# A change to a kernel

A Trainium2 kernel in raw Bass. Each change is traced through the code before it is run; then its result is given, and at the end why.

## The inputs

From the reference program:

~~~python
D_MODEL = 1024
BATCH = 1
SEQ = 512
DEPTH = 1
SSD_EXPAND = 2
D_INNER = SSD_EXPAND * D_MODEL
SSD_HEAD_DIM = 64
SSD_HEADS = D_INNER // SSD_HEAD_DIM
SSD_GROUPS = 8
SSD_STATE = 128
SSD_CONV = 5
SSD_CHUNK = 128
CONV_DIM = D_INNER + 2 * SSD_GROUPS * SSD_STATE
ATTN_HEAD_DIM = 64
ATTN_Q_HEADS = D_MODEL // ATTN_HEAD_DIM
ATTN_KV_HEADS = 4
ATTN_WIDTH = ATTN_Q_HEADS * ATTN_HEAD_DIM
KV_WIDTH = ATTN_KV_HEADS * ATTN_HEAD_DIM
WINDOW = 128
BLOCK = 128
N_BUCKETS = 32
MAX_DISTANCE = 128
D_FF = 4 * D_MODEL
EPS = 1e-6
IN_SPLITS = (D_INNER, CONV_DIM, 2 * SSD_HEADS, ATTN_WIDTH, KV_WIDTH, KV_WIDTH, 2 * D_MODEL)
N_IN = sum(IN_SPLITS)
N_MEM = 256
MIX_WIDTH = D_MODEL
M_HEADS = 4
M_WIDTH = MIX_WIDTH // 2
M_DV = M_WIDTH // M_HEADS
M_DK = M_DV // 2
CONV_K = 4
CHUNK = 64
F_BIAS_LO = 3.0
F_BIAS_HI = 6.0
A_HEADS = 4
A_DV = 128
A_WIDTH = A_HEADS * A_DV
Q_LORA = 256
KV_LORA = 128
NOPE_DIM = 128
ROPE_DIM = 64
A_QK = NOPE_DIM + ROPE_DIM
ROPE_THETA = 10000.0
X_HEADS = 4
def setup_inputs(seed=0):
    out = dict(first_inputs(seed))
    for name, value in second_inputs(seed + 1).items():
        if name != "x":
            out[name + "_2"] = value
    return out
def setup_inputs(seed=0):
    import zlib
    import numpy as np
    out = dict(_drawn_inputs(seed))
    spreads = {}
    factors = {'d_skip': 2.787,
     'attn_sink': 8.0,
     'norm_mix_g_2': 4.614,
     'conv_b_2': 7.895,
     'b_igate_2': 64.0,
     'm_out_g_2': 8.0,
     'cq_norm_g_2': 8.0,
     'ckv_norm_g_2': 6.325,
     'qk_norm_q_2': 8.0,
     'qk_norm_k_2': 8.0,
     'a_out_g_2': 7.409,
     'norm_x_g_2': 8.0,
     'norm_mem_g_2': 8.0,
     'xq_norm_g_2': 8.0,
     'xk_norm_g_2': 8.0,
     'norm_ffn_g_2': 4.51}
    for name, (base, spread) in spreads.items():
        noise = np.random.default_rng([zlib.crc32(name.encode()), seed]).standard_normal(out[name].shape)
        drawn = base * np.exp(spread * noise) if base else spread * noise
        out[name] = __import__('jax').numpy.asarray(drawn.astype(out[name].dtype))
    for name, factor in factors.items():
        out[name] = (out[name] * factor).astype(out[name].dtype)
    return out
~~~

## The kernel

This version passes the check below. Parts that the changes do not touch are left out, as marked.

~~~python
from contextlib import ExitStack
import numpy as np
import concourse.bass as bass
from concourse import mybir
F32 = mybir.dt.float32
F32R = mybir.dt.float32r
I32 = mybir.dt.int32
ALU = mybir.AluOpType
ACT = mybir.ActivationFunctionType
AX = mybir.AxisListType
P = 128
S = 512
T = S // P
# ... lines 14 to 17 left out
D_INNER, GROUPS, STATE, HEADS, HD = 2048, 8, 128, 32, 64
R = HEADS // GROUPS
# ... lines 20 to 38 left out
def build_program(nc, io, out):
    ctx = ExitStack()
    with ctx:
# ... lines 42 to 44 left out
        def sem(name):
            if name not in semaphores:
                semaphores[name] = ctx.enter_context(nc.semaphore(name))
            return semaphores[name]
# ... lines 49 to 53 left out
        with nc.sbuf_tensor("a_free_hi", [P, 16, S], F32) as a_free_hi, nc.sbuf_tensor("a_free_lo", [P, 16, S], F32) as a_free_lo:
# ... lines 55 to 59 left out
        banks = [ctx.enter_context(nc.psum_tensor(f"bank{i}", [P, 512], F32)) for i in range(8)]
# ... lines 61 to 71 left out
        small = sb("small", [P, 128])
# ... lines 73 to 76 left out
        def A(off, n):
            return arena[:, off:off + n]
# ... lines 79 to 156 left out
        def cols_act(act, first, last, bank):
            act.wait_ge(col_turned, 1 if first == 0 else 2)
            for i in range(first, last):
                n = col_tile_rows(i)
                act.activation(cols[:, i * P:i * P + n], bank[:, (i - first) * P:(i - first) * P + n], ACT.Copy)
# ... lines 162 to 238 left out
        L_gate_m = [Linear(1, DB, 256, [0, 128], column_panels(w_in2, 1024, 1))]
        L_ukv = Linear(1, 1, 1024, [0] * 2 * T, lambda i: rows_of(io["w_ukv_2"][0]))
        L_gate_m.append(Linear(1, DB, 256, [0, 128], column_panels(w_in2, 1280, 1)))
# ... lines 242 to 278 left out
        def dve_link(ins):
            steps["dve"] += 1
            ins.then_inc(dve_steps, 1)
            nc.vector.wait_ge(dve_steps, steps["dve"])
        def counted(semaphore, before):
            return lambda k: (semaphore, before + k + 1)
        def pe_panel(pe, L, i, j0, X, koff=0, ntok=S, only=None, ready=None, ks=None):
# ... lines 286 to 291 left out
            for j, off in enumerate(L.offs):
                if only is not None and j != only:
# ... lines 294 to 324 left out
        def pe_panel_with_root(pe, L, i):
            pe_panel(pe, L, i, i, h_x, only=0)
            root_sum_pe(pe)
            pe_panel(pe, L, i, i, h_x, only=1, ks=range(0, 4))
            root_row_pe(pe)
            pe_panel(pe, L, i, i, h_x, only=1, ks=range(4, DB))
        def pe_panel_tokens(pe, L, i, j0, X, only=None, width=None):
            xh, xl = X
            slot = (L.p0 + j0) % 2
            width = width or L.w
            pe.wait_ge(split_ready, L.p0 + i + 1)
            for j in range(T // 2):
                if only is not None and j != only:
                    continue
                blk = L.b0 + i * L.nb + j
                pe.wait_ge(acc_free, blk - 3)
                for t in range(2):
                    tok = slice((2 * j + t) * P, (2 * j + t + 1) * P)
                    for k in range(L.kb):
                        wh, wl = (w[:, slot, k * width:(k + 1) * width] for w in (w_hi, w_lo))
                        for n, (a, b) in enumerate(((xh, wh), (xl, wh), (xh, wl))):
                            mm = pe.matmul(banks[blk % 4][:, t * width:(t + 1) * width], a[:, k, tok], b,
                                           start=(k == 0 and n == 0), stop=(k == L.kb - 1 and n == 2))
                mm.then_inc(acc_ready, 1)
# ... lines 349 to 367 left out
        h_x = (h_hi, h_lo)
# ... lines 369 to 383 left out
        def act_to_features(act, dst, d0, nb, gain, tiles, ring=banks[4:8], first=0):
            for b in range(first, nb):
# ... lines 386 to 388 left out
                scale = gain(b) if gain else 1.0
                act.activation(dst[0][:, d0 + b, 0:tiles * P], ring[b % len(ring)][:, 0:tiles * P], ACT.Copy,
                               scale=scale).then_inc(tp_hi, 1)
        def dve_to_features(dve, dst, d0, nb, gain, tiles, ring=banks[4:8], first=0):
            for b in range(first, nb):
# ... lines 394 to 399 left out
                if gain:
                    ins = dve.scalar_tensor_tensor(lo, src, gain(b), hi, ALU.mult, ALU.subtract)
                else:
                    ins = dve.tensor_tensor(lo, src, hi, ALU.subtract)
# ... lines 404 to 407 left out
        ss, var, rstd = small[:, 0:16], small[:, 16:32], small[:, 32:48]
        def act_row_stats(act, pieces, n, landed=None):
            c = rs_n["act"]
            rs_n["act"] += 1
            for i, (src, scratch) in enumerate(pieces):
                if landed:
                    act.wait_ge(landed[i], 16)
                act.activation(scratch, src, ACT.Square, accum_out=ss[:, i:i + 1])
# ... lines 416 to 418 left out
        def dve_row_stats(dve, n, width, per=1):
# ... lines 420 to 422 left out
            src = ss[:, 0:n]
            if per > 1:
                dve_link(dve.tensor_reduce(var[:, 0:n], ss[:, 0:n * per].rearrange("p (n k) -> p n k", k=per), AX.X, ALU.add))
# ... lines 426 to 433 left out
        nx_sq, nx_acc, nx_sum, nx_root, nx_hi, nx_lo, nx_add = (sem(f"nx_{k}") for k in ("sq", "acc", "sum", "root", "hi", "lo", "add"))
# ... lines 435 to 440 left out
        nx_n = {k: 0 for k in ("sq", "acc", "sum", "root", "rooted", "hd")}
# ... lines 442 to 472 left out
        def root_act(act):
            nx_n["root"] += 1
            act.wait_ge(nx_sum, nx_n["root"])
            act.activation(nstat, banks[4][:, 0:T], ACT.Sqrt, scale=1.0 / D, bias=eps_col).then_inc(nx_root, 1)
# ... lines 477 to 488 left out
        NORM_ROW = {"mix2": a_free_lo[:, 14, :], "norm_x": A(3072, 512)}
        RROW = NORM_ROW["mix2"]
        def unscaled_act(act, gain, ready, dst=h_x, slow=False):
            for b in range(DB):
                act.wait_ge(*ready(b))
                act.activation(dst[0][:, b, :], xT[:, b, :], ACT.Copy, scale=colv(gain, b)).then_inc(nx_hi, 1)
# ... lines 495 to 501 left out
            else:
                nx_n["root"] += 1
        def unscaled_dve(dve, gain, b, dst=h_x):
            dve.wait_ge(nx_hi, nx_n["hd"] + 1)
            nx_n["hd"] += 1
            dve.scalar_tensor_tensor(dst[1][:, b, :], xT[:, b, :], colv(gain, b), dst[0][:, b, :].bitcast(F32), ALU.mult, ALU.subtract).then_inc(nx_lo, 1)
# ... lines 508 to 542 left out
        XSQUARE = a_free_hi[:, 0:8, :].rearrange("p (t b) s -> p t (b s)", t=T)
        x_landed = [sem(f"x_landed{t}") for t in range(T)]
        x_rstd, x_scaled = sem("x_rstd"), sem("x_scaled")
        def start_pe(pe):
            pe.wait_ge(x_scaled, T)
            for b in range(DB + 1):
                if b < DB:
                    pe_to_features(pe, XIN, T, b + 1, first=b)
                if b:
                    pe_panel(pe, L_dt, 0, 0, h_x, ready=counted(tp_free, 0), ks=range(b - 1, b))
# ... lines 553 to 555 left out
        def start_scale_act(act):
            act.wait_ge(x_rstd, 1)
            for t in range(2, T):
                act.activation(XIN[:, t, :], XIN[:, t, :], ACT.Copy, scale=rstd[:, t:t + 1]).then_inc(x_scaled, 1)
        def start_dve(dve):
# ... lines 561 to 565 left out
            dve_to_features(dve, h_x, 0, DB, gain_of("pre_mix"), T)
# ... lines 567 to 586 left out
        def act_evac(act, L, dst):
            for b in range(L.n * L.nb):
                act.wait_ge(acc_ready, L.b0 + b + 1)
                act.activation(dst(b), acc(L, b), ACT.Copy).then_inc(acc_free, 1)
# ... lines 591 to 595 left out
        CHD = A(o, 256).rearrange("p (n d h) -> p n d h", n=T, d=2); o += 256
# ... lines 597 to 617 left out
        def dt_stage_act(act):
            act.wait_ge(acc_ready, L_dt.b0 + 1)
            act.activation(dtT[0:64, :], acc(L_dt, 0, 0, 64), ACT.Copy).then_inc(acc_free, 1)
            act.activation(tmps[7][:, 0:64], colv("a_log", 0, 64), ACT.Exp).then_inc(dt_act, 1)
            act.wait_ge(dt_dve, 1)
            act.activation(tmps[2], tmps[1], ACT.Exp).then_inc(dt_act, 1)
# ... lines 624 to 626 left out
            act.activation(OUTD, banks[5][:, 0:256], ACT.Exp).then_inc(dt_act, 1)
            act.activation(STW, banks[5][:, 256:512], ACT.Exp).then_inc(dt_act, 1)
            total = banks[6][:, 0:256].rearrange("p (c d h) -> p c d h", c=T, d=2)
            act.activation(CHD[:, 1:3, 0, :], total[:, 1:3, 0, :], ACT.Exp)
            for n in (1, 2):
                act.activation(CHD[:, n, 1, :], total[:, chunk_of(1, n), 1, :], ACT.Exp)
# ... lines 633 to 641 left out
        def dt_stage_dve(dve):
# ... lines 643 to 660 left out
            dve.tensor_tensor(ADT_LO, ADT, rounded.bitcast(F32), ALU.subtract).then_inc(adt_split, 2)
# ... lines 662 to 677 left out
        last2 = [t[:, 14:16, :].rearrange("p b s -> p (b s)") for t in (a_free_hi, a_free_lo)]
# ... lines 679 to 694 left out
        def head(ap, d, c, g):
# ... lines 696 to 704 left out
        def conv_center_act(act, g, b):
# ... lines 706 to 708 left out
            act.activation(PB[g % 2][:, b, :], acc(L, j), ACT.Identity, scale=colv(f"conv_w{CONV // 2}", cb),
# ... lines 710 to 747 left out
        def tok_act(act, g, which):
            x_ = XTOK[g % 2]
            dsts = (btok, x_[:, :, 0:128], x_[:, :, 128:256])
            for n in which:
                b, bank = TOK[n]
                act.wait_ge(gt_ready, 3 * g + n + 1)
                act.activation(dsts[n], banks[bank][:].rearrange(t_f, t=T), ACT.Copy).then_inc(gt_done, 1)
# ... lines 755 to 776 left out
        def states_dve(dve, g):
            for n in range(3):
# ... lines 779 to 784 left out
                kept = CHD[:, n, :, g * R:(g + 1) * R].unsqueeze(3).broadcast_to([P, 2, R, HD])
                d_h_f = "p d (h f) -> p d h f"
                dve_link(dve.tensor_tensor(both_states(n).rearrange(d_h_f, h=R), both_states(n - 1).rearrange(d_h_f, h=R), kept, ALU.mult))
# ... lines 788 to 824 left out
        def chunk_act(act, g, c):
# ... lines 826 to 829 left out
            act.activation(EX, banks[4][:], ACT.Exp).then_inc(df_exp, 1)
# ... lines 831 to 886 left out
        gn_sum, gn_mean, gn_sqrt, gn_root = (sem(f"gn_{k}") for k in ("sum", "mean", "sqrt", "root"))
        def gnorm_act(act, g):
            act.wait_ge(y_done, 4 * g + 4)
            y, scratch = XTOK[g % 2], ZTOK[g % 2]
            for t in range(T):
                act.activation(scratch[:, t, :], y[:, t, :], ACT.Square, accum_out=ss[:, t:t + 1])
# ... lines 893 to 895 left out
            preload(act, ACT.Exp if g + 1 < GROUPS else ACT.Sigmoid)
            act.wait_ge(gn_root, g + 1)
            for t in range(T):
                ins = act.activation(y[:, t, :], y[:, t, :], ACT.Copy, scale=rstd[:, t:t + 1])
            ins.then_inc(rs_x, 1)
        def gnorm_dve(dve, g):
            dve.wait_ge(gn_sum, g + 1)
            dve.tensor_scalar(var[:, 0:T], ss[:, 0:T], 1.0 / 256, EPS, ALU.mult, ALU.add).then_inc(gn_mean, 1)
# ... lines 904 to 921 left out
        def ssd_block_pe(pe, g, b):
            if g < GROUPS:
                L, j = ssd_block(L_ssd[g], b)
                (pe_panel if b < 4 else pe_panel_tokens)(pe, L, 0, 0, h_x, only=j)
            else:
                pe_panel(pe, L_gate_ssd, b // 2, b // 2, h_x, only=b % 2)
# ... lines 928 to 948 left out
        HIGH_BY_ACT = list(range(L_ssd[1][1].p0, L_gate_ssd.p0)) + [L.p0 for L in (L_va, L_low, L_vb, *L_gate_m)]
        high_by_act = sem("high_by_act")
        def split_high_act(act, L, i=0):
# ... lines 952 to 954 left out
            act.activation(w_hi[:, slot, 0:size], raw[:, slot, 0:size], ACT.Copy).then_inc(high_by_act, 1)
        def ssd_stage_act(act):
# ... lines 957 to 962 left out
            for g in range(GROUPS):
# ... lines 964 to 968 left out
                preload(act, ACT.Sqrt if g else ACT.Exp)
                if g:
                    gnorm_act(act, g - 1)
                for c in range(T):
# ... lines 973 to 987 left out
                    if c + 1 < T:
                        preload(act, ACT.Exp)
# ... lines 990 to 1029 left out
        def ssd_out_act(act):
# ... lines 1031 to 1033 left out
            for b in range(DB):
                act.wait_ge(mt_ready, b + 1)
                act.activation(MEMT[:, b, :], banks[4 + b % 4][:, 0:N_MEM], ACT.Copy, scale=colv("norm_mem", b)).then_inc(mt_read, 1)
# ... lines 1037 to 1102 left out
        def attn_act(act, units, mem, hooks=None):
            n0 = at_base["act"]
            at_base["act"] += len(units)
            def probs(u):
# ... lines 1107 to 1111 left out
                act.activation(L, L, ACT.Exp, scale=-1.0, bias=stat[:, s:s + 1], accum_out=stat[:, s + 1:s + 2]).then_inc(at_p, 1)
            def copy(u):
# ... lines 1114 to 1118 left out
                act.activation(mem[1][n % 2][:, 0:w["n"]], turn_bank[:, 0:w["n"]], ACT.Copy).then_inc(at_c, 1)
# ... lines 1120 to 1125 left out
        def attn_dve(dve, units, mem, hooks=None):
            n0 = at_base["dve"]
            at_base["dve"] += len(units)
            def logits(u):
# ... lines 1130 to 1140 left out
                dve.tensor_tensor_reduce(L, score_bank[n % 2][:, 0:w["n"]], w["bias"], -w["scale"], w["low"], ALU.add, ALU.min,
# ... lines 1142 to 1168 left out
        def bias_act(act):
            act.wait_ge(br_ready, 1)
            act.activation(bias_row[0:16, :], banks[7][0:16, :], ACT.Copy, scale=8.0).then_inc(br_done, 1)
# ... lines 1172 to 1177 left out
        upper = [t[:, 8:16, :].rearrange("p b s -> p (b s)") for t in (a_free_hi, a_free_lo)]
# ... lines 1179 to 1189 left out
        def window_units():
            units = []
            for g in range(KV_HEADS):
                for r in range(REP):
                    h = g * REP + r
                    for n in range(T):
                        k0, k1 = max(0, n - 1) * P, min(T, n + 2) * P
                        j0 = k0 - (n - 1) * P
                        units.append(dict(
                            q=[(QS[g % 2][:, r, n * P:(n + 1) * P], KS[g % 2][:, part, k0:k1]) for part in range(2)],
                            n=k1 - k0, bias=BIAS[:, r, j0:j0 + k1 - k0], scale=HD ** -0.5, low=colv("neg_sink", h), sink=colv("neg_sink", h),
# ... lines 1201 to 1213 left out
        def window_pe(pe):
            pe_linear(pe, L_attn[0][0], h_x)
            pe_linear(pe, L_attn[0][1], h_x)
            window_v_pe(pe, 0)
            hooks = {}
            def parts(u, L, b=0):
                for n in range(DB // PART):
                    hooks[u + n] = [lambda n=n: pe_panel(pe, L, 0, 0, h_x, only=b, ks=range(n * PART, (n + 1) * PART))]
# ... lines 1222 to 1233 left out
            pe_panel(pe, L_gate_attn[DB - 1], 0, 0, h_x)
        def window_q_act(act, g, b):
            L = L_attn[g][0]
            act.wait_ge(acc_ready, L.b0 + b + 1)
            for i, rows in enumerate(HALVES):
                act.activation(QS[g % 2][rows, 2 * b + i, :], acc(L, b)[rows], ACT.Copy).then_inc(wq_hi, 1)
        def window_q_dve(dve, g, b):
# ... lines 1241 to 1243 left out
            for i, rows in enumerate(HALVES):
                q = QS[g % 2][:, 2 * b + i, :]
                ins = dve.tensor_tensor(q[HALVES[1 - i]], acc(L, b)[rows], q[rows].bitcast(F32), ALU.subtract)
            ins.then_inc(acc_free, 1)
        def window_kv_act(act, g):
            L = L_attn[g][1]
            act.wait_ge(acc_ready, L.b0 + 1)
            for rows in HALVES:
                act.activation(KS[g % 2][rows, 0, :], acc(L, 0, 0, 64), ACT.Copy)
            act.activation(VT[64:128, :], acc(L, 0, 64, 128), ACT.Copy).then_inc(wk_hi, 1)
        def window_k_dve(dve, g):
# ... lines 1255 to 1257 left out
            for rows in HALVES:
                ins = dve.tensor_tensor(KS[g % 2][rows, 1, :], acc(L, 0, 0, 64), KS[g % 2][0:64, 0, :].bitcast(F32), ALU.subtract)
            ins.then_inc(acc_free, 1)
        def window_v_act(act, g):
            L = L_attn[g][1]
            act.wait_ge(acc_ready, L.b0 + 2)
            act.activation(VTOK[g % 2], acc(L, 1)[:, 0:256].rearrange("p (t f) -> p t f", t=T), ACT.Copy).then_inc(acc_free, 1)
# ... lines 1265 to 1332 left out
        def mix_act(act):
            for b in range(DB):
                act.wait_ge(mixed, b + 1)
                act.activation(a_hi[:, 8 + b, :], YS[:, b, :], ACT.Copy).then_inc(mix_hi, 1)
# ... lines 1337 to 1343 left out
            for b in range(DB):
                act.wait_ge(acc_ready, L_o.b0 + b + 1)
                act.activation(YA[:, b, :], acc(L_o, b), ACT.Copy).then_inc(acc_free, 1)
# ... lines 1347 to 1349 left out
        def mix_dve(dve):
            def low(b):
                dve.wait_ge(mix_hi, b + 1)
                dve.tensor_tensor(a_lo[:, 8 + b, :], YS[:, b, :], a_hi[:, 8 + b, :].bitcast(F32), ALU.subtract).then_inc(mix_lo, 1)
# ... lines 1354 to 1372 left out
        def mlp_pe(pe, k):
            for half in range(2):
                L1, L2 = L_mlp[k][half]
                if half:
                    pe_linear(pe, L1, h_x)
                else:
                    pe_panel_rows(pe, L1, 0, h_x, normed(("pre_mlp", "ffn")[k]))
                    pe_panel_with_root(pe, L1, 1)
                    with pe.Fori(0, L1.n // 2 - 1) as i:
                        for j in range(2):
                            pe_panel(pe, L1, i * 2 + (2 + j), j, h_x)
# ... lines 1384 to 1386 left out
        def mlp_act(act, k):
            for half in range(2):
                L1, L2 = L_mlp[k][half]
                def high(b):
                    act.wait_ge(acc_free, L1.b0 + b + 1)
                    act.activation(a_hi[:, b, :], SQR[b % 2], ACT.Copy).then_inc(ml_hi, 1)
# ... lines 1393 to 1411 left out
        def mlp_dve(dve, k):
            for half in range(2):
                L1, L2 = L_mlp[k][half]
                n0 = 32 * k + 16 * half
                def low(b):
                    dve.wait_ge(ml_hi, n0 + b + 1)
                    dve.tensor_tensor(a_lo[:, b, :], SQR[b % 2], a_hi[:, b, :].bitcast(F32), ALU.subtract).then_inc(ml_lo, 1)
# ... lines 1419 to 1432 left out
                        dve.wait_ge(acc_ready, L2.b0 + b + 1)
                        dve.tensor_tensor(to[:, b, :], to[:, b, :], acc(L2, b), ALU.add).then_inc(acc_free, 1)
                        if k == 0 and b:
                            square_dve(dve, b - 1)
                    if k == 0:
                        square_dve(dve, DB - 1)
                        post_dve(dve, "post_mlp", "mix2")
        sp_hi, sp_lo = sem("sp_hi"), sem("sp_lo")
        sp_n = {"act": 0, "dve": 0}
        def split_act(act, src, d, n=S):
            sp_n["act"] += 1
            act.activation(a_hi[:, d, 0:n], src, ACT.Copy).then_inc(sp_hi, 1)
        def split_dve(dve, src, d, n=S):
            sp_n["dve"] += 1
            dve.wait_ge(sp_hi, sp_n["dve"])
            dve.tensor_tensor(a_lo[:, d, 0:n], src, a_hi[:, d, 0:n].bitcast(F32), ALU.subtract).then_inc(sp_lo, 1)
        def flat(t, b0, n):
            return t[:, b0:b0 + n, :].rearrange("p b s -> p (b s)")
        QM = A(0, 1024).rearrange("p (b s) -> p b s", b=2)
# ... lines 1452 to 1458 stand in the diff
        VM = A(4864, T * 5 * 129).rearrange("p (t h f) -> p t h f", t=T, h=5)
        OM = A(7444, 2048).rearrange("p (t f) -> p t f", t=T)
        CONV_IN = [a_free_hi[:, b, :] for b in (13, 14, 5, 6)]
        GCOL = small[:, 72:88].rearrange("p (t h) -> p t h", t=T)
        NCOL = small[:, 88:104].rearrange("p (t h) -> p t h", t=T)
        EOFF = (0, 512, 896, 1152)
        EWS = [EW, flat(a_free_hi, 8, 3)]
        MDIAG, MMASK = [a_free_lo[:, 8, :], a_free_lo[:, 9, :]], a_free_lo[:, 10, 0:P]
        OM_RING = banks[0:4]
        SINP, SINM, COS = (A(9748 + 128 * i, 128).rearrange("p (t f) -> p t f", t=T) for i in range(3))
        AQ, BQ = (a_free_hi[:, 11, 256 * i:256 * (i + 1)].rearrange("p (t f) -> p t f", t=T) for i in range(2))
        AK, BK = (w.rearrange("p (t f) -> p t f", t=T) for w in (A(4096, 256), a_free_hi[:, 4, 0:256]))
        CQT = A(7444, 1024).rearrange("p (t f) -> p t f", t=T)
        CKT = A(8468, 768).rearrange("p (t f) -> p t f", t=T)
        KX = a_free_hi[:, 15, 0:256].rearrange("p (t f) -> p t f", t=T)
        KR2 = a_free_hi[:, 12, :].rearrange("p (t f) -> p t f", t=T)
        TURNED = [A(o, 256).rearrange("p (h f) -> p h f", h=A_HEADS) for o in (4096, 9492)]
        QT = [flat(t, 0, 3)[:, 768 * i:768 * (i + 1)] for t in (a_free_hi, a_free_lo) for i in range(2)]
        RT = [A(3072 + 256 * t, 256) for t in range(T)]
        KT = [RING[0], RING[1], a_free_lo[:, 3, :], a_free_hi[:, 15, :]]
        SQUARES = [a_free_hi[:, 3, :], a_free_hi[:, 12, :]]
        K_SQUARES = [a_free_hi[:, b, 256 * i:256 * (i + 1)].rearrange("p (h f) -> p h f", h=2) for b in (3, 12) for i in range(2)]
        VL = flat(a_free_lo, 11, 4).rearrange("p (h t f) -> p h t f", h=A_HEADS, t=T)
        QN, KN = a_free_hi[:, 4:8, :], a_free_lo[:, 4:8, :]
        QR, KR = a_free_hi[:, 13:15, :], a_free_lo[:, 15, :]
        OA = A(0, 2048).rearrange("p (t f) -> p t f", t=T)
# ... lines 1485 to 1491 stand in the diff
        def rope_tables_dve(dve):
            a, k, c = (A(2048 + 128 * i, 128) for i in range(3))
            pos = A(2432, T)
            t_f = "p (t f) -> p t f"
            two_pi = 2 * np.pi
            c1 = 6.28125
            c2 = float(np.float32(np.floor((two_pi - c1) * 2 ** 21) / 2 ** 21))
            c3 = float(two_pi - c1 - c2)
            dve.wait_ge(pos_loaded, 16 * T)
            dve_link(dve.tensor_copy(pos, colv("pos", 0, T).bitcast(I32)))
            dve_link(dve.tensor_tensor(a.rearrange(t_f, t=T), pos.unsqueeze(2).broadcast_to([P, T, 32]),
                                       colv("inv", 0, 32).unsqueeze(1).broadcast_to([P, T, 32]), ALU.mult))
            dve_link(dve.tensor_scalar(k, a, float(1 / two_pi), 12582912.0, ALU.mult, ALU.add))
            dve_link(dve.tensor_scalar(k, k, -12582912.0, None, ALU.add))
            for part in (c1, c2, c3):
                dve_link(dve.scalar_tensor_tensor(a, k, -part, a, ALU.mult, ALU.add))
            lim = 3.1415925
            dve_link(dve.tensor_scalar(c, a, float(np.pi / 2), None, ALU.add))
            dve_link(dve.tensor_scalar(k, c, float(np.pi), float(-two_pi), ALU.is_gt, ALU.mult))
# ... lines 1511 to 1514 left out
        def rope_tables_act(act):
            act.wait_ge(lt["ang"], 1)
            k, c = A(2176, 128), A(2304, 128)
            for dst, src, sign in ((SINM, k, -1.0), (SINP, k, 1.0), (COS, c, 1.0)):
                act.activation(dst.rearrange("p t f -> p (t f)"), src, ACT.Sin, scale=sign).then_inc(lt["sin"], 1)
# ... lines 1520 to 1537 left out
        def conv_dve2(dve):
# ... lines 1539 to 1541 left out
            for b in range(5):
                if b < 4:
# ... lines 1544 to 1556 left out
                    ins.then_inc(ml["conv"], 1)
                if b:
                    dve.wait_ge(ml["uc"], b)
                    split_dve(dve, RING[(b - 1) % 2], b - 1)
        def conv_act2(act, b):
            act.wait_ge(ml["conv"], b + 1)
            act.activation(RING[b % 2], RING[b % 2], ACT.Silu).then_inc(ml["uc"], 1)
            act.wait_ge(ml["uc"], b + 1)
            split_act(act, RING[b % 2], b)
        def gates_in_act(act):
            act.wait_ge(acc_ready, L_if.b0 + 1)
            act.activation(GATE_ROWS, acc(L_if, 0, 0, 2 * M_HEADS), ACT.Copy).then_inc(acc_free, 1)
        def gates_dve(dve):
            r2, e, u, lnu, d1, m, lf = GATE_PARTS
            f = GATES[:, :, M_HEADS:2 * M_HEADS]
            dve.wait_ge(ml["gates"], 1)
            for t in range(T):
                ins = dve.scalar_tensor_tensor(GATES[:, t, :], banks[4][:, 8 * t:8 * t + 8], nstat[:, t:t + 1], colv("if_bias", 0, 8), ALU.mult, ALU.add)
            dve_link(ins)
            dve.scalar_tensor_tensor(r2, f, -1.0, f, ALU.mult, ALU.min).then_inc(ml["dve"], 1)
            dve.wait_ge(ml["act"], 1)
            dve.tensor_scalar(u, e, 1.0, None, ALU.add).then_inc(ml["dve"], 1)
            dve.wait_ge(ml["dve"], 2)
            dve.wait_ge(ml["act"], 2)
            softplus_tail(dve, e, u, lnu, d1, m, e)
# ... lines 1582 to 1591 stand in the diff
            dve.drain().then_inc(ml["dve"], 1)
        def gates_act(act):
            r2, e, u, lnu = GATE_PARTS[0:4]
            act.wait_ge(ml["dve"], 1)
            act.activation(e, r2, ACT.Exp).then_inc(ml["act"], 1)
            act.wait_ge(ml["dve"], 2)
            act.activation(lnu, u, ACT.Ln).then_inc(ml["act"], 1)
        def tokens_act(act, L, i, dst, func=ACT.Copy, width=None, only=None):
            width = width or L.w
            for j in range(T // 2):
                if only is not None and j != only:
                    continue
                act.wait_ge(acc_ready, L.b0 + i * L.nb + j + 1)
                for t in range(2):
                    row = 2 * j + t
                    out_ = dst(row)
                    src = acc(L, i * L.nb + j)[:, t * width:(t + 1) * width]
                    if len(out_.shape) == 3:
                        src = src.rearrange("p (h f) -> p h f", h=out_.shape[1])
                    ins = act.activation(out_, src, func, scale=nstat[:, row:row + 1])
                ins.then_inc(acc_free, 1)
        def cq_act(act, j):
            tokens_act(act, L_cq, 0, lambda t: CQT[:, t, :], only=j)
        def ckv_act(act, j):
            tokens_act(act, L_low, 0, lambda t: CKT[:, t, :], width=LOW_W, only=j)
        def low_rank_squares_act(act, parts):
            unused = flat(a_free_hi, 4, 4)
            for c, n, src in parts:
                for t in range(T):
                    w = 128 * (c + t)
                    act.activation(unused[:, w:w + n] if c else a_free_lo[:, 4 + t, 0:n], src[:, t, :], ACT.Square, accum_out=lstat[:, c + t:c + t + 1])
        def low_rank_root_act(act):
            act.drain().then_inc(lt["ss"], 1)
            act.wait_ge(lt["ss"], 1)
            for c, n in ((0, 256), (4, 128), (8, 64)):
                ins = act.activation(lstat[:, c:c + T], lstat[:, c:c + T], ACT.Sqrt, scale=1.0 / n, bias=eps_col)
            ins.then_inc(lt["root"], 1)
        def low_rank_scale_act(act):
            act.wait_ge(lt["inverse"], 1)
            for t in range(T):
                act.activation(CQT[:, t, :], CQT[:, t, :], ACT.Copy, scale=lstat[:, t:t + 1])
            for t in range(T):
                ins = act.activation(CKT[:, t, 0:128], CKT[:, t, 0:128], ACT.Copy, scale=lstat[:, 4 + t:5 + t])
            ins.then_inc(lt["low"], 1)
        def low_rank_dve(dve):
            dve.wait_ge(lt["root"], 1)
# ... lines 1638 to 1642 left out
        def q_block_act(act, i):
# ... lines 1644 to 1646 left out
            act.activation(QT[t][:, j * 384:(j + 1) * 384], bank, ACT.Copy)
# ... lines 1648 to 1650 left out
        def q_root_act(act, t):
            act.wait_ge(lt["red"], 2 * t + 2)
            c = 12 + 8 * t
            act.activation(lstat[:, c:c + 4], lstat[:, c:c + 4], ACT.Sqrt, scale=1.0 / NOPE, bias=eps_col)
            act.activation(lstat[:, c + 4:c + 8], lstat[:, c + 4:c + 8], ACT.Sqrt, scale=1.0 / ROPE, bias=eps_col).then_inc(lt["root"], 1)
# ... lines 1656 to 1662 left out
        def q_norm_dve(dve, t):
            c = 12 + 8 * t
            q = QT[t].rearrange("p (h f) -> p h f", h=A_HEADS)
            dve.wait_ge(lt["root"], t + 2)
# ... lines 1667 to 1671 left out
        def k_block_act(act, i):
# ... lines 1673 to 1675 left out
            act.activation(KT[t][:, j * 256:(j + 1) * 256].rearrange("p (h f) -> p h f", h=2), kv[:, :, 0:NOPE], ACT.Copy)
            act.activation(VL[:, 2 * j:2 * j + 2, t, :], kv[:, :, NOPE:256], ACT.Copy)
# ... lines 1678 to 1684 left out
        def k_root_act(act):
            act.wait_ge(lt["red"], 4 * T)
            act.activation(lstat[:, 44:60], lstat[:, 44:60], ACT.Sqrt, scale=1.0 / NOPE, bias=eps_col).then_inc(lt["root"], 1)
        def k_norm_dve(dve):
            dve.wait_ge(lt["root"], T + 2)
# ... lines 1690 to 1696 left out
        def turn_pe(pe, f):
            if f >= 4:
                pe.wait_ge(lt["kept"], 6 if 6 <= f < 9 else f - 2 if f == 9 else f - 3)
            bank = turned_bank(f)
            if f < 4:
                pe.wait_ge(lt["qn"], f + 1)
                parts = [(h * P, QT[f][:, h * A_QK:h * A_QK + NOPE]) for h in range(A_HEADS)]
            elif f < 6:
                first = 2 * (f - 4)
                pe.wait_ge(lt["qn"], first + 2)
                parts = [(c * 256 + n * P, RT[first + n][:, c * P:(c + 1) * P]) for c in range(2) for n in range(2)]
            else:
                pe.wait_ge(lt["kn"], f - 5)
                parts = [(h * P, KT[f - 6][:, h * P:(h + 1) * P]) for h in range(A_HEADS)]
            for c, part in parts:
                mm = pe.transpose(bank[:, c:c + P], part, ident[:])
            mm.then_inc(lt["turn"], 1)
        def turned_act(act, f):
            act.wait_ge(lt["turn"], f + 1)
            bank = turned_bank(f)
            if 4 <= f < 6:
                first = 256 * (f - 4)
                act.activation(QR[:, :, first:first + 256], bank[:].rearrange("p (c s) -> p c s", c=2), ACT.Copy).then_inc(lt["kept"], 1)
            else:
                dst, gain, t = (QN, "qn", f) if f < 4 else (KN, "kn", f - 6)
                act.activation(dst[:, :, t * P:(t + 1) * P], bank[:].rearrange("p (h f) -> p h f", h=A_HEADS), ACT.Copy,
                               scale=colv(gain)).then_inc(lt["kept"], 1)
# ... lines 1724 to 1734 left out
        def mlstm_pe(pe):
            pe_panel_rows(pe, L_u, 0, h_x, normed("mix2"))
            pe_panel_with_root(pe, L_u, 1)
            pe_panel_tokens(pe, L_cq, 0, 0, h_x)
            pe_panel_tokens(pe, L_va, 0, 0, h_x)
            pe_panel_tokens(pe, L_low, 0, 0, h_x, width=LOW_W)
# ... lines 1741 to 1748 left out
            pe_panel_tokens(pe, L_vb, 0, 0, h_x)
            pe_panel(pe, L_if, 0, 0, h_x)
# ... lines 1751 to 1754 left out
            pe.wait_ge(lt["kr"], 1)
            for t in range(T):
                mm = pe.transpose(banks[7][:, t * P:(t + 1) * P], KR2[:, t, :], ident[:])
            mm.then_inc(lt["kr"], 1)
            pe.wait_ge(acc_free, L_if.b0 + 1)
            pe.wait_ge(tp_free, low + 1)
            for t in range(T):
                mm = pe.transpose(banks[4][:, 8 * t:8 * t + 8], GATE_ROWS[:, t * P:(t + 1) * P], ident[0:8, 0:8])
            mm.then_inc(ml["gates"], 1)
            pe.wait_ge(split_ready, L_uq.p0 + 1)
            pe.wait_ge(tp_free, low + 3)
            for i in range(2 * T):
                up_pe(pe, L_uq, i, 8, 384)
            pe.wait_ge(ml["dve"], 3)
            for bank, part in ((banks[5], GATE_PARTS[6]), (banks[6], GATES[:, :, 0:M_HEADS])):
                for t in range(T):
                    mm = pe.transpose(bank[0:M_HEADS, t * P:(t + 1) * P], part[:, t, :], ident[:])
            mm.then_inc(ml["rows"], 1)
            pe_panel_tokens(pe, L_gate_m[0], 0, 0, h_x)
# ... lines 1774 to 1790 stand in the diff
            for h in range(M_HEADS):
                p0 = 64 * (h % 2)
                for bs in range(T):
                    u = 4 * h + bs
                    n = S - bs * P
                    if u >= 2:
                        pe.wait_ge(ml["w"], u - 1)
                    pe.matmul(banks[u % 2][:, 0:n], KM[p0:p0 + 64, h // 2, bs * P:(bs + 1) * P], QM[p0:p0 + 64, h // 2, bs * P:S],
                              start=True, stop=True).then_inc(ml["qk"], 1)
                if h + 1 < M_HEADS:
                    mlstm_bc_pe(pe, h + 1)
                else:
                    pe.wait_ge(ml["exp"], 4 * M_HEADS)
                if h == 0:
                    pe.wait_ge(lt["kept"], 10)
                for bj in range(T):
                    u = 4 * h + bj
                    pe.wait_ge(ml["w"], u + 1)
                    if h:
# ... lines 1810 to 1813 left out
                    mm.then_inc(ml["num"], 1)
        def mlstm_bc_pe(pe, h):
            if h:
                pe.wait_ge(ml["exp"], 4 * h)
            else:
                pe.wait_ge(lt["kept"], 4)
            pe.matmul(banks[7][:], ident[0:4, h:h + 1].broadcast_to([4, P]), ROW[1], start=True, stop=True).then_inc(ml["bc"], 1)
        def mlstm_arg_dve(dve, h):
            dve.wait_ge(ml["bc"], h + 1)
            blocks = "p (t f) -> p t f"
            dve.tensor_tensor(MDIAG[h % 2].rearrange(blocks, t=T), banks[7][:].rearrange(blocks, t=T),
                              MMASK.unsqueeze(1).broadcast_to([P, T, P]), ALU.add).then_inc(ml["arg"], 1)
        def mlstm_exp_act(act, h):
            act.wait_ge(ml["arg"], h + 1)
            if h >= 2:
                act.wait_ge(ml["num"], 4 * (h - 1))
            for bs in range(T):
                c, n, g = EOFF[bs], S - bs * P, GCOL[:, bs, h:h + 1]
                ins = act.activation(EWS[h % 2][:, c:c + P], MDIAG[h % 2][:, bs * P:(bs + 1) * P], ACT.Exp, bias=g)
                if n > P:
                    ins = act.activation(EWS[h % 2][:, c + P:c + n], banks[7][:, (bs + 1) * P:S], ACT.Exp, bias=g)
                ins.then_inc(ml["exp"], 1)
        def mlstm_act(act):
# ... lines 1837 to 1844 left out
            for j in range(2):
                tokens_act(act, L_va, 0, lambda t: VM[:, t, 1:3, 0:128], only=j)
# ... lines 1847 to 1852 left out
            for h in range(M_HEADS):
                act.wait_ge(acc_ready, L_low.b0 + T // 2 + h + 1)
                p0 = 64 * (h % 2)
                act.activation(QM[p0:p0 + 64, h // 2, :], acc(L_low, T // 2 + h, 0, 64), ACT.Copy)
                act.activation(KM[p0:p0 + 64, h // 2, :], acc(L_low, T // 2 + h, 64, P), ACT.Copy).then_inc(acc_free, 1)
            low_rank_squares_act(act, [(4, 128, CKT[:, :, 0:128]), (8, 64, CKT[:, :, 128:192])])
            low_rank_root_act(act)
            tokens_act(act, L_vb, 0, lambda t: VM[:, t, 3:5, 0:128], only=0)
            low_rank_scale_act(act)
            tokens_act(act, L_vb, 0, lambda t: VM[:, t, 3:5, 0:128], only=1)
            gates_in_act(act)
            act_to_features(act, a_x, 8, 2, lambda b: colv("cq", b), T, banks[4:6])
            act_to_features(act, a_x, 10, 1, lambda b: colv("ckv"), T, banks[6:7])
            act.wait_ge(lt["kr"], 2)
            act.activation(KR, banks[7][:], ACT.Copy)
            split_high_act(act, L_gate_m[0])
            for i in range(2 * T):
                q_block_act(act, i)
                if i == 1:
                    gates_act(act)
# ... lines 1873 to 1892 stand in the diff
            for f in range(6, 10):
                turned_act(act, f)
            for h in range(M_HEADS):
                if h + 1 < M_HEADS:
                    mlstm_exp_act(act, h + 1)
                else:
                    preload(act, ACT.Sqrt)
                for bj in range(T):
                    u = 4 * h + bj
                    act.wait_ge(ml["out"], u + 1)
                    act.activation(a_free_hi[:, h, bj * P:(bj + 1) * P], VM[:, bj, h, 0:128], ACT.Square, accum_out=ss[:, u:u + 1])
            act.drain().then_inc(ml["ss"], 1)
            act.wait_ge(ml["ss"], 1)
            act.activation(rstd[:, 0:16], ss[:, 0:16], ACT.Sqrt, scale=1.0 / M_DV, bias=eps_col).then_inc(ml["root"], 1)
        def mlstm_dve(dve):
            ones_v = VM[:, :, :, 128:129]
            dve.memset(ones_v, 1.0)
            conv_dve2(dve)
# ... lines 1911 to 1925 stand in the diff
            for h in range(M_HEADS):
                for bs in range(T):
                    u = 4 * h + bs
                    n = S - bs * P
                    E = EWS[h % 2][:, EOFF[bs]:EOFF[bs] + n]
                    dve.wait_ge(ml["exp"], u + 1)
                    dve.wait_ge(ml["qk"], u + 1)
                    dve.scalar_tensor_tensor(E, banks[u % 2][:, 0:n], M_DK ** -0.5, E, ALU.mult, ALU.mult).then_inc(ml["w"], 1)
                if h + 1 < M_HEADS:
                    mlstm_arg_dve(dve, h + 1)
                total, size, inverse = (stat[:, 4 * i:4 * i + 4] for i in range(3))
                for bj in range(T):
                    dve.wait_ge(ml["num"], 4 * h + bj + 1)
                    ins = dve.tensor_copy(total[:, bj:bj + 1], banks[2 + bj][:, 128:129])
                dve_link(ins)
                dve_link(dve.scalar_tensor_tensor(size, total, -1.0, total, ALU.mult, ALU.max))
                dve_link(dve.tensor_tensor(size, size, NCOL[:, :, h], ALU.max))
                dve_link(dve.reciprocal(inverse, size))
                for bj in range(T):
                    dve.tensor_scalar(VM[:, bj, h, 0:128], banks[2 + bj][:, 0:128], inverse[:, bj:bj + 1], None, ALU.mult).then_inc(ml["out"], 1)
        def heads_gate_dve(dve, h):
            if h == 0:
                dve.wait_ge(ml["root"], 1)
# ... lines 1949 to 1953 left out
            ins.then_inc(ml["head"], 1)
        def latent_units():
            units = []
            for h in range(A_HEADS):
                rows = slice(64 * (h % 2), 64 * (h % 2) + 64)
                for n in range(T):
                    nk = (n + 1) * P
                    sl = slice(n * P, (n + 1) * P)
                    units.append(dict(q=[(QN[:, h, sl], KN[:, h, 0:nk]), (QR[rows, h // 2, sl], KR[rows, 0:nk])], n=nk,
                                      bias=cmask[:, (3 - n) * P:S], scale=A_QK ** -0.5, low=3e38, sink=None, loaded=None,
                                      v=[VL[:, h, kb, :] for kb in range(n + 1)], out=OA[:, n, h * P:(h + 1) * P],
                                      square=(a_free_hi[:, 15, 0:P], ss[:, 4 * h + n:4 * h + n + 1])))
            return units
        HEAD_AT = {"scale": 2, "turn": 4, "hi": 5, "lo": 6}
        def latent_pe(pe):
            first = tp_n["pe"]
            hooks = {HEAD_AT["turn"] + h: [lambda h=h: pe_to_features(pe, OM, T, h + 1, OM_RING, counted(ml["head"], 0), first=h)] for h in range(4)}
# ... lines 1971 to 1973 left out
            for b in range(4):
                pe_panel(pe, L_out2, b // 2, b // 2, a_x, only=b % 2, ks=range(0, 4))
# ... lines 1976 to 1978 left out
        def latent_act(act):
            act.dma_start(MEMB, mem_dram.ap()).then_inc(mem_loaded, 16)
            preload(act, ACT.Exp)
# ... lines 1982 to 1986 left out
        def latent_dve(dve):
            gain = gain_of("m_out")
            hooks = {}
            for h in range(4):
                hooks.setdefault(HEAD_AT["scale"] + h, []).append(lambda h=h: heads_gate_dve(dve, h))
# ... lines 1992 to 2001 left out
        def heads_norm_dve(dve, o_, inv_width):
# ... lines 2003 to 2005 left out
            dve.tensor_scalar(var[:, 0:16], ss[:, 0:16], inv_width, EPS, ALU.mult, ALU.add).then_inc(rs_var, 1)
# ... lines 2007 to 2013 left out
        def memory_pool(pool):
            memory = MEMB.rearrange("p (b s) -> p b s", b=DB)
            pool.wait_ge(mem_loaded, 16)
            pool.wait_ge(acc_ready, L_gate_m[1].b0 + 2)
            pool.tensor_tensor(h_hi[:, :, 0:N_MEM], memory, one[:].unsqueeze(2).broadcast_to([P, DB, N_MEM]), ALU.mult).then_inc(mem_hi, 1)
            pool.wait_ge(mem_hi, 1)
            pool.tensor_tensor(h_lo[:, :, 0:N_MEM], memory, h_hi[:, :, 0:N_MEM].bitcast(F32), ALU.subtract).then_inc(mem_lo, 1)
# ... lines 2021 to 2035 left out
        def scale_dve(dve, n, outs, p0=0, tiles=T):
            dve.wait_ge(la["row"], n + 1)
            for rows, gain in outs:
                ins = dve.scalar_tensor_tensor(rows, rows, gain, ROW_RING[n % 3][p0:P, 0:tiles * P], ALU.mult, ALU.mult)
# ... lines 2040 to 2051 left out
        def cross_units():
            return [dict(q=[(XQ[:, h, n * P:(n + 1) * P], XK[:, h, :])], n=N_MEM, bias=cmask[:, 0:N_MEM], scale=X_HD ** -0.5, low=3e38,
                         sink=None, loaded=None, v=[XV[:, kb, h * P:(h + 1) * P] for kb in range(X_TILES)], out=XO[:, n, h * P:(h + 1) * P])
                    for h in range(X_HEADS) for n in range(T)]
        def cross_pe(pe):
            for b in range(4):
                pe_panel(pe, L_out2, b // 2, b // 2, a_x, only=b % 2, ks=range(4, DB), ready=counted(tp_free, tp_n["pe"] - 4 - 4))
# ... lines 2059 to 2061 left out
            for i in range(L_kvx.n):
                pe_panel(pe, L_kvx, i, i, h_x, ntok=N_MEM)
# ... lines 2064 to 2089 left out
        def kvx_act(act, b):
            act.wait_ge(acc_ready, L_kvx.b0 + b + 1)
            dst = XK[:, b, :] if b < X_HEADS else XVT[:, b - X_HEADS, :]
            act.activation(dst, acc(L_kvx, b, 0, P, N_MEM), ACT.Copy).then_inc(acc_free, 1)
        def cross_act(act):
# ... lines 2095 to 2098 left out
            act.wait_ge(nx_inverse, nx_n["root"])
# ... lines 2100 to 2105 left out
            for b in range(4):
                act.wait_ge(xa_v, b + 1)
                act.activation(XV[:, :, b * P:(b + 1) * P], banks[5 + b % 2][:, 0:N_MEM].rearrange("p (t f) -> p t f", t=X_TILES),
                               ACT.Copy).then_inc(xa_vt, 1)
            act.wait_ge(la["sum"], 2 * X_HEADS)
            act.activation(lstat[:, 0:cross_cols], SUM_BANK[:, 0:cross_cols], ACT.Sqrt, scale=1.0 / X_HD, bias=eps_col).then_inc(la["root"], 1)
            preload(act, ACT.Exp)
            attn_act(act, cross_units(), XMEM)
            act_to_features(act, a_x, 0, 4, None, T)
        def cross_dve(dve):
# ... lines 2116 to 2120 left out
            dve.wait_ge(la["root"], 1)
# ... lines 2122 to 2168 left out
        def _(pool):
# ... lines 2170 to 2194 left out
            def split(idx, slot, size, landed, free):
# ... lines 2196 to 2208 left out
                for k in range(PIECES):
# ... lines 2210 to 2212 left out
                    ins = pool.tensor_tensor(w_lo[:, slot, part], raw[:, slot, part], w_hi[:, slot, part].bitcast(F32), ALU.subtract)
# ... lines 2214 to 2233 left out
        def _(act):
# ... lines 2235 to 2243 left out
            act_to_features(act, h_x, 0, DB, gain_of("pre_mix"), T)
# ... lines 2245 to 2267 left out
        def _(dve):
# ... lines 2269 to 2283 left out
            residual_dve(dve, L_ox, h_x, "ffn")
# ... lines 2285 to 2338 left out
~~~

## The check

Each version is built for the chip and then run in the instruction-level simulator with its race detector on. The run must end, and the outputs must be finite and agree with the reference within bounds. A version can fail by a data race, a semaphore race, a deadlock, NaN or inf, wrong values, a read of memory that it has not written, or a refusal by the build. The simulator fills memory that was never written with NaN and refuses most reads of bytes that still belong to an earlier tile. The race detector takes semaphore waits and drains, with what follows from them, as order. Queue order serves between TensorE's matmuls and transposes, except in the row-tile case below; on another engine it does not order a compute instruction's write after an earlier compute instruction's read, whatever the distance. It also counts as data races, when nothing orders them, two engines on one PSUM bank and 32-partition quadrant, reads included; two matmuls from different row tiles of one tiling mode into one bank and quadrant; and two Pool instructions in which different Q7 cores both read or both write the same 16 partitions, the cores being counted from each operand's start partition. A wait on an engine's compute instruction covers its earlier compute instructions. Most reads of SBUF or PSUM bytes last written under another tensor's name are refused, padding included.

## Change 1, to the kernel above

~~~diff
--- before.py
+++ after.py
@@ -1452,7 +1452,7 @@
         KM = A(1024, 1024).rearrange("p (b s) -> p b s", b=2)
         RING = [A(2048, 512), A(2560, 512)]
         EW = A(3072, 1280)
-        ROW = [r[0:4, :] for r in (a_free_hi[:, 13, :], A(4352, 512), a_free_hi[:, 14, :], a_free_hi[:, 7, :])]
+        ROW = [r[0:4, :] for r in (a_free_lo[:, 8, :], A(4352, 512), a_free_lo[:, 9, :], a_free_hi[:, 8, :])]
         GATE_ROWS = a_free_hi[0:2 * M_HEADS, 13, :]
         GATES = A(9236, 32).rearrange("p (t g) -> p t g", t=T)
         GATE_PARTS = [A(9268 + 16 * i, 16).rearrange("p (t h) -> p t h", t=T) for i in range(7)]
@@ -1485,7 +1485,7 @@
         free6 = [t[:, b, :] for t in (a_free_hi, a_free_lo) for b in (8, 9, 10)]
         AMEM = free6[0:4], free6[4:6]
         MEMB = A(2048, 2048)
-        ml = {k: sem("ms_" + k) for k in ("gates", "rows", "conv", "uc", "qk", "act", "dve", "pe", "arg", "exp", "w", "num", "out", "bc", "head", "ss", "root")}
+        ml = {k: sem("ms_" + k) for k in ("gates", "rows", "rows_in", "conv", "uc", "qk", "act", "dve", "pe", "arg", "exp", "w", "num", "out", "bc", "head", "ss", "root")}
         lt = {k: sem("lt_" + k) for k in ("ang", "sin", "table", "ss", "root", "inverse", "low", "kr", "red", "qn", "k", "kn", "turn", "kept")}
         la = {k: sem("la_" + k) for k in ("sq", "sum", "root", "inverse", "row", "out")}
         SUM_BANK, ROW_RING = banks[4], banks[5:8]
@@ -1582,10 +1582,10 @@
             dve.scalar_tensor_tensor(lf, f, 0.0, e, ALU.min, ALU.subtract).then_inc(ml["dve"], 1)
         def gate_rows_dve(dve):
             r2, r3, r4, r5 = ROW
-            dve.wait_ge(ml["rows"], 1)
+            dve.wait_ge(ml["rows_in"], 1)
             zero = cmask[0:4, 0:1].broadcast_to([4, S])
-            dve_link(dve.tensor_tensor_scan(r4, banks[5][0:4, :], zero, 0.0, ALU.add, ALU.add))
-            dve_link(dve.tensor_tensor(r2, banks[6][0:4, :], r4, ALU.subtract))
+            dve_link(dve.tensor_tensor_scan(r4, r5, zero, 0.0, ALU.add, ALU.add))
+            dve_link(dve.tensor_tensor(r2, r2, r4, ALU.subtract))
             dve_link(dve.tensor_tensor_scan(r3, r2, r2, 0.0, ALU.max, ALU.max))
             dve_link(dve.tensor_tensor(r5, r4, r3, ALU.add))
             dve_link(dve.tensor_scalar(r3, r3, -1.0, None, ALU.mult))
@@ -1774,17 +1774,19 @@
             pe.wait_ge(split_ready, L_ukv.p0 + 1)
             for i in range(2 * T):
                 up_pe(pe, L_ukv, i, 10, 512)
-            pe.wait_ge(ml["act"], 3)
-            for r, c in ((0, 0), (2, 16)):
+            pe.wait_ge(ml["rows_in"], 1)
+            for f in range(6):
+                turn_pe(pe, f)
+            pe_panel_tokens(pe, L_gate_m[1], 0, 0, h_x, only=0)
+            pe.wait_ge(lt["kept"], 6)
+            pe.wait_ge(ml["dve"], 4)
+            for r, c in ((0, 0), (3, 16)):
                 for t in range(T):
                     mm = pe.transpose(banks[6][:, c + t * 4:c + t * 4 + 4], ROW[r][:, t * P:(t + 1) * P], ident[0:4, 0:4])
             mm.then_inc(ml["pe"], 1)
-            pe.wait_ge(ml["act"], 4)
-            for f in range(6):
-                turn_pe(pe, f)
-            pe_panel_tokens(pe, L_gate_m[1], 0, 0, h_x, only=0)
             mlstm_bc_pe(pe, 0)
             pe_panel_tokens(pe, L_gate_m[1], 0, 0, h_x, only=1)
+            pe.wait_ge(ml["act"], 3)
             for f in range(6, 10):
                 turn_pe(pe, f)
             pe.wait_ge(acc_free, L_gate_m[1].b0 + 2)
@@ -1873,20 +1875,22 @@
                 if i >= 3 and i % 2:
                     q_root_act(act, (i - 3) // 2)
             q_root_act(act, T - 1)
+            act.wait_ge(ml["rows"], 1)
+            act.activation(ROW[3], banks[5][0:4, :], ACT.Copy)
+            act.activation(ROW[0], banks[6][0:4, :], ACT.Copy).then_inc(ml["rows_in"], 1)
             tokens_act(act, L_gate_m[0], 0, lambda t: OM[:, t, 0:256], ACT.Sigmoid)
             split_high_act(act, L_gate_m[1])
-            act.wait_ge(ml["dve"], 4)
-            act.activation(ROW[2], ROW[3], ACT.Exp, scale=-1.0).then_inc(ml["act"], 1)
             for i in range(2 * T):
                 k_block_act(act, i)
-            act.wait_ge(ml["pe"], 1)
-            act.activation(GCOL, banks[6][:, 0:16].rearrange("p (t h) -> p t h", t=T), ACT.Copy)
-            act.activation(NCOL, banks[6][:, 16:32].rearrange("p (t h) -> p t h", t=T), ACT.Copy).then_inc(ml["act"], 1)
             for f in range(6):
                 turned_act(act, f)
             k_root_act(act)
             tokens_act(act, L_gate_m[1], 0, lambda t: OM[:, t, 256:512], ACT.Sigmoid, only=0)
             preload(act, ACT.Exp)
+            act.wait_ge(ml["pe"], 1)
+            act.activation(GCOL, banks[6][:, 0:16].rearrange("p (t h) -> p t h", t=T), ACT.Copy)
+            act.activation(NCOL, banks[6][:, 16:32].rearrange("p (t h) -> p t h", t=T), ACT.Exp, scale=-1.0).then_inc(ml["act"], 1)
+            act.wait_ge(ml["act"], 3)
             mlstm_exp_act(act, 0)
             tokens_act(act, L_gate_m[1], 0, lambda t: OM[:, t, 256:512], ACT.Sigmoid, only=1)
             preload(act, ACT.Exp)
@@ -1911,15 +1915,16 @@
             low_rank_dve(dve)
             dve_to_features(dve, a_x, 8, 2, lambda b: colv("cq", b), T, banks[4:6])
             dve_to_features(dve, a_x, 10, 1, lambda b: colv("ckv"), T, banks[6:7])
-            gates_dve(dve)
             for i in range(2 * T):
                 q_sums_dve(dve, i)
+                if i == 1:
+                    gates_dve(dve)
                 if i >= 3 and i % 2:
                     q_norm_dve(dve, (i - 3) // 2)
             q_norm_dve(dve, T - 1)
-            gate_rows_dve(dve)
             for i in range(2 * T):
                 k_sums_dve(dve, i)
+            gate_rows_dve(dve)
             k_norm_dve(dve)
             dve_link(dve.tensor_scalar(MMASK, m_gt[:].bitcast(F32), NEG, None, ALU.mult))
             mlstm_arg_dve(dve, 0)
~~~

### Trace

1. The hunks in diff order.
- `ROW` moves: r2 = `a_free_lo` block 8, r3 = `A(4352,512)` as before, r4 = `a_free_lo` block 9, r5 = `a_free_hi` block 8, partitions 0-3 in each.
- A new semaphore `ml["rows_in"]`.
- `gate_rows_dve` waits for `rows_in`, scans r5 instead of bank 5, and subtracts r4 from r2 in place instead of from bank 6.
- PE: turns 0-5 wait for `rows_in` 1 instead of `act` 4. The transposes of ROW[0] and ROW[3] into bank 6 come after `kept` 6 and `dve` 4. `act` 3 is waited before turns 6-9.
- ACT: banks 5 and 6 are copied to ROW[3] and ROW[0]. The Exp on rows goes; `NCOL` becomes Exp of bank 6 with scale -1, incrementing `act` to 3.
- DVE: `gates_dve` moves into the q loop at i = 1, `gate_rows_dve` to after the k sums.

2. Are the new ROW bytes free when ACT writes them? `MDIAG` is `a_free_lo` 8 and 9, and `EWS[1]` is `a_free_hi` 8-10. `a_x` blocks 8 and 9 hold cq and block 10 holds ckv (`act_to_features(act, a_x, 8, 2, ...)`). The names and the early-closing `with` suggest that `a_hi` lies over `a_free_hi`; the allocation is left out. On that reading, cq is read on PE only by `up_pe(pe, L_uq, i, 8, 384)`, all eight of which precede the transposes that increment `ml["rows"]`. ACT has `act.wait_ge(ml["rows"], 1)` before its first write, and a wait on a PE transpose covers the earlier matmuls. L_ukv reads from block 10, which no ROW touches. The DVE read of the cq high part reaches ACT through the `tp_free` wait, L_uq and `rows`.

3. What else sits near these blocks? Low-rank squares use `a_free_lo` 4-7 and up to column 128*11+64 = 1472 of `a_free_hi` 4-7 (below block 7). QT uses 0-2, SQUARES 3 and 12, AQ/BQ 11, VL `a_free_lo` 11-14, QN `a_free_hi` 4-7, KN `a_free_lo` 4-7. None is block 8 or 9.

4. Who reads ROW, and under which name were its bytes last written? r5 and r2 are written on 4 rows by 512 columns by ACT under the `a_free` names; r4 and r3 by DVE. The readers use the same views, so no unwritten or foreign byte is read.

5. `gate_rows_dve` by hand: r4 = scan(r5), r2 = r2 - r4, r3 = running max of r2, r5 = r4 + r3, r3 = -r3. Each is in a `dve_link`, so the in-place r2 and the overwrite of r5 follow finished reads. The SBUF inputs all start at partition 0, in one quadrant. The `dve.drain()` then takes `ml["dve"]` from 3 to 4.

6. The values: formerly ROW[2] = exp(-r5) was transposed to columns 16-31. Now `((0, 0), (3, 16))` transposes r5 and ACT applies Exp with scale -1.0. NCOL is the same quantity. GCOL is still r2 transposed. The broadcast matmul still reads ROW[1] = -r3.

7. Later overwrites: `mlstm_arg_dve(0)` writes all of `a_free_lo` 8 after `bc` 1, issued on PE behind the ROW[0] transposes, so the reads are over. Block 9 (r4) is written by arg 1, long after its linked DVE reads. `EWS[1]` over ROW[3] is written by `mlstm_exp_act(act, 1)`, after `arg` 2 and after ACT's own wait on `pe` 1.

8. The removed `pe.wait_ge(ml["act"], 4)` also implied that every `k_block_act` had read its bank. Can turn 0 now strike a bank still being read? `L_ukv = Linear(1, 1, 1024, [0] * 2 * T, ...)` has eight blocks, as `acc` counts them. With `banks[blk % 4]` that puts L_ukv in banks 0-3, under `acc_free`. The body of `up_pe` is left out; but the rows transposes into banks 5 and 6 follow L_uq with only `dve` 3 waited, which fits only ups outside those banks. `turned_bank` is left out too; the waits f-3, 6, and f-2 at f = 9 fit banks 4-7 for f = 0-3, 4 and 5 for f = 4, 5, then 4, 5, 6, 4 with bank 7 left to `bc`. So k reads and turns do not share banks.

9. Banks 5 and 6 under that map: ACT copies bank 5, then bank 6 with `rows_in`. Its FIFO makes the wait cover both, so turns 1 and 2 are safe. Bank 4's gate columns are read by DVE in `gates_dve`; turn 0 waits `qn` 1, which comes from `q_norm_dve` at i = 3, after gates at i = 1. Bank 7's KR copy precedes `rows_in` on ACT. The second use of bank 6 waits `kept` 6, past turn 2. Turn 8 on bank 6 waits `act` 3, past the GCOL and NCOL reads.

10. Deadlock at i = 1: ACT does `q_block_act(1)` and then `gates_act`, waiting for `dve` 1. DVE does `q_sums_dve(1)`, which needs only that block, then `gates_dve`: `gates` 1 comes from PE before L_uq, r2 gives `dve` 1, Exp gives `act` 1, u gives `dve` 2, Ln gives `act` 2, and lf gives `dve` 3. PE's rows wait then clears. No ring.

11. Onwards: ACT finishes q 7 and q_root 3, then waits `rows`, which needs eight ups whose blocks ACT has emptied and `dve` 3. `rows_in` becomes 1. The gate_m[0] tokens need only PE panels; the eight k blocks also need DVE's sums, through `lt["red"]`. PE passes `rows_in`, and turns 0-5 run against `turned_act` 0-5. `k_root_act` waits `red` 16, supplied by `k_sums_dve`. DVE then runs `gate_rows_dve`, whose `rows_in` is long met.

12. The end: gate_m[1] j = 0 is issued by PE before its `dve` 4 wait, so ACT's tokens clear. PE transposes, `pe` = 1. ACT writes GCOL and NCOL, `act` = 3. DVE's k norm has root T+2 = 6 from ACT, then arg 0 has `bc` 1. ACT's exp 0 runs, the second half of gate_m[1] is read, and turns 6-9 follow. Everything advances.

13. Same-engine read of GCOL: exp uses it as bias on ACT, and queue order alone would be doubtful. The Trainium skill's VectorE page reports a ScalarE accumulator result read stale as the next op's scale operand. The added `act.wait_ge(ml["act"], 3)` closes this. NCOL on DVE follows `exp`, `w` and `num`, which cover it.

14. Semaphores: `rows_in` and `pe` have one increment each. `act` is 1, 2, 3 from ACT alone; `dve` 1-4 from DVE alone. PE waits `dve` 3 and then 4, in order. No printed line still waits for `act` 4.

15. Operand rules: ACT reads PSUM and writes fp32 SBUF, Exp reads bank 6, and the scan now has SBUF inputs. The PE transposes have K = 4 from partition 0, as before. All are legal.

16. Weighing: no fault was found. The riskiest access is turn 0-5 writing banks after only `rows_in`, closed by the block counts of `Linear(..., [0] * 2 * T, ...)` placing k blocks in banks 0-3. Next is ROW over cq's bytes, closed by `act.wait_ge(ml["rows"], 1)`. What remains is the left-out `up_pe` and `turned_bank`. The change is expected to pass.

Verdict before the run: it passes the check (chance of passing: 83 in 100).

### Result

The version passed the check.

## Why change 1 passed

A near version failed with a data race:

~~~text
RaceCondition: Single-core race (core 0)
READ(small) without proper synchronization with prior op WRITE(small) which is Activation instruction #818, but this READ is only synchronized with Activation instructions through #814.
Prior Instruction I-4435 : ACT Activation wait:S[ms_pe]>=1 out=[dt.float32@small_set+72:[[128, 128], [1, 16]]] in=[dt.float32@bank6_set:[[512, 128], [1, 16]], 0, 1, 0] func=ActivationFunctionType.Copy 
Current Instruction I-4438 : ACT Activation wait:S[ms_arg]>=1 out=[dt.float32@arena_set+3072:[[10240, 128], [1, 128]]] in=[dt.float32@a_free_lo_set+4096:[[8192, 128], [1, 128]], dt.float32@small_set+72:[[128, 128], [1, 1]], 1, 0] func=ActivationFunctionType.Exp 
~~~

From that version to this one:

~~~diff
--- before.py
+++ after.py
@@ -1891,4 +1891,5 @@
             act.activation(GCOL, banks[6][:, 0:16].rearrange("p (t h) -> p t h", t=T), ACT.Copy)
             act.activation(NCOL, banks[6][:, 16:32].rearrange("p (t h) -> p t h", t=T), ACT.Exp, scale=-1.0).then_inc(ml["act"], 1)
+            act.wait_ge(ml["act"], 3)
             mlstm_exp_act(act, 0)
             tokens_act(act, L_gate_m[1], 0, lambda t: OM[:, t, 256:512], ACT.Sigmoid, only=1)
~~~

The tightest place is `GCOL` on ACT. The change moves the two copies out of bank 6 to directly before `mlstm_exp_act(act, 0)`, whose first instruction takes `GCOL[:, bs, h:h + 1]` as its bias.

The near version lacks only `act.wait_ge(ml["act"], 3)`. Its message names the pair: I-4435 writes `small` from column 72, 16 columns (`GCOL = small[:, 72:88]`), and I-4438, the Exp that waits for `ms_arg`, reads `small_set+72` as its bias. The read was synchronized only through #814, while the write is #818. Program order on ACT did not count.

In this version the `NCOL` Exp raises `ml["act"]` to 3. The two earlier increments come from `gates_act`, so the value 3 can only mean that `NCOL` has finished, and by the check's text a wait on an engine's compute instruction covers its earlier compute instructions, the `GCOL` copy among them.

The rule comes from the message and the check. The skill's VectorE page supports it for the chip: a ScalarE accumulator output read as the next op's `scale` operand came back stale without a semaphore. A plain copy read as bias is not measured there.

In the earlier kernel the `GCOL` copy stood before the six `turned_act` calls, and the printed lines order it: PE passed `pe.wait_ge(ml["act"], 4)`, which only the finished `NCOL` copy could satisfy, before its turns, and `turned_act` waits for those turns with `act.wait_ge(lt["turn"], f + 1)`. The change removes that PE wait and puts the copies after the `turned_act` calls, so this order is lost.

The trace in hindsight. The forecast was right, and step 13 holds the decisive line: it asks about the `GCOL` read and closes it with the added wait. Step 16 ranks `GCOL` nowhere and calls turns 0-5 "the riskiest access", though the near run shows the `GCOL` read was the fragile one.

Step 14 says "`dve` 1-4 from DVE alone" and `act` 1, 2, 3 from ACT alone; the printed increments agree. Step 3's 1472 recounts: 128*11 + 64.

Steps 2, 8 and 9 rest on left-out lines: the `a_hi` allocation, `up_pe`, `turned_bank`. The pass settles for the checker that those accesses are ordered, though not that the inferred bank map is exact.

To carry over. When a change moves an ACT write of a small per-partition operand to just before the ACT instruction that takes it as bias, check for an explicit drain, or for a wait on a semaphore that only that write, a later ACT compute instruction, or an engine that has itself waited for one of them, can bring to the awaited value.
